# A change to a kernel

A Trainium2 kernel in Tile. Each change is traced through the code before it is run; then its result is given, and at the end why.

## The inputs

From the reference program:

~~~python
D_MODEL = 1024
BATCH = 1
SEQ = 256
DEPTH = 1
CHUNK = 64
QBLOCK = 128
SB_HEADS = 8
SB_HEAD_DIM = 64
SB_WIDTH = SB_HEADS * SB_HEAD_DIM
HG_HEADS = 8
HG_KDIM = 64
HG_VDIM = 64
HG_WIDTH = HG_HEADS * HG_KDIM
HG_VWIDTH = HG_HEADS * HG_VDIM
N_BRANCHES = 2
N_GROUPS = 4
EXPERTS_PER_GROUP = 4
N_EXPERTS = N_GROUPS * EXPERTS_PER_GROUP
TOP_K_INNER = 2
D_EXPERT = 512
IN_COLS = 3 * SB_WIDTH + 2 * HG_WIDTH + 2 * HG_VWIDTH + N_BRANCHES * D_MODEL
EPS = 1e-6
kernel_name = 'hybrid_stickbreak_hgrn2_hmoe'
_drawn_inputs = setup_inputs
def setup_inputs(seed: int = 0) -> dict:
    key = jax.random.key(seed)
    ks = jax.random.split(key, 17)
    f32 = jnp.float32
    def nrm(k, shape, scale):
        return jax.random.normal(k, shape, f32) * scale
    return {
        'x': nrm(ks[0], (BATCH, SEQ, D_MODEL), 1.0),
        'ln1_g': 1.0 + nrm(ks[1], (DEPTH, D_MODEL), 0.02),
        'w_in': nrm(ks[2], (DEPTH, D_MODEL, IN_COLS), D_MODEL ** -0.5),
        'w_branch_sb': nrm(ks[3], (DEPTH, SB_WIDTH, D_MODEL), SB_WIDTH ** -0.5),
        'w_branch_hg': nrm(ks[4], (DEPTH, HG_VWIDTH, D_MODEL), HG_VWIDTH ** -0.5),
        'hg_norm_g': 1.0 + nrm(ks[5], (DEPTH, HG_VWIDTH), 0.02),
        'hg_lb_logits': nrm(ks[6], (DEPTH + 1, HG_WIDTH), 0.1),
        'w_out': nrm(ks[7], (DEPTH, D_MODEL, D_MODEL), D_MODEL ** -0.5),
        'ln2_g': 1.0 + nrm(ks[8], (DEPTH, D_MODEL), 0.02),
        'w_router_group': nrm(ks[9], (DEPTH, D_MODEL, N_GROUPS), D_MODEL ** -0.5),
        'b_router_group': nrm(ks[10], (DEPTH, N_GROUPS), 0.01),
        'w_router_expert': nrm(ks[11], (DEPTH, D_MODEL, N_EXPERTS), D_MODEL ** -0.5),
        'b_router_expert': nrm(ks[12], (DEPTH, N_EXPERTS), 0.01),
        'w_exp_gate': nrm(ks[13], (DEPTH, N_EXPERTS, D_MODEL, D_EXPERT), D_MODEL ** -0.5),
        'w_exp_up': nrm(ks[14], (DEPTH, N_EXPERTS, D_MODEL, D_EXPERT), D_MODEL ** -0.5),
        'w_exp_down': nrm(ks[15], (DEPTH, N_EXPERTS, D_EXPERT, D_MODEL), D_EXPERT ** -0.5),
        'final_g': 1.0 + nrm(ks[16], (D_MODEL,), 0.02),
    }
def setup_inputs(seed=0):
    import zlib
    import numpy as np
    out = dict(_drawn_inputs(seed))
    spreads = {}
    factors = {'hg_norm_g': 5.07,
     'hg_lb_logits': 3.515,
     'ln2_g': 3.441,
     'b_router_group': 5.835,
     'b_router_expert': 6.584,
     'final_g': 2.864}
    for name, (base, spread) in spreads.items():
        noise = np.random.default_rng([zlib.crc32(name.encode()), seed]).standard_normal(out[name].shape)
        drawn = base * np.exp(spread * noise) if base else spread * noise
        out[name] = __import__('jax').numpy.asarray(drawn.astype(out[name].dtype))
    for name, factor in factors.items():
        out[name] = (out[name] * factor).astype(out[name].dtype)
    return out
~~~

## The kernel

This version passes the check below. Parts that the changes do not touch are left out, as marked.

~~~python
import contextlib
from contextlib import ExitStack
import concourse.bass as bass
import concourse.tile as tile
from concourse import mybir
from concourse.masks import make_identity
from concourse._compat import with_exitstack
F32 = mybir.dt.float32
F32R = mybir.dt.float32r
BF16 = mybir.dt.bfloat16
I32 = mybir.dt.int32
AF = mybir.ActivationFunctionType
ALU = mybir.AluOpType
AX = mybir.AxisListType
PSUM = bass.MemoryType.PSUM
P = 128
NTOK = 256
D = 1024
KT = D // P
NE = 16
DE = 512
CAP = 64
EPS = 1e-6
THRESH = CAP
@with_exitstack
def hybrid_kernel(ctx: ExitStack, tc: tile.TileContext, x, ln1_g, w_in, w_bsb, w_bhg, hg_norm_g,
                  hg_lb, w_out, ln2_g, w_rg, b_rg, w_re, b_re, w_gate, w_up, w_down, final_g, out):
    nc = tc.nc
    cp = ctx.enter_context(tc.tile_pool(name="cp", bufs=1))
    bp = ctx.enter_context(tc.tile_pool(name="bp", bufs=1, reuse_waits="tile"))
    ps = ctx.enter_context(tc.tile_pool(name="ps", bufs=1, space=PSUM, reuse_waits="tile"))
# ... lines 32 to 38 left out
    def nosync(ins, after):
        tc.add_manual_dep(ins, after.name, mybir.DependencyInfo(
            mybir.DependencyClass.NoSync, mybir.DependencyReason.DATA), reason="table order")
    def act_set(name):
        ld = nc.scalar.preload_act_table_set(name).ins
        for i in special + barrier:
            nosync(ld, i)
        special.clear()
        barrier[:] = [ld]
    def act(out_, in_, func, **kw):
        i = nc.scalar.activation(out_, in_, func, **kw)
        if func in (AF.Exp, AF.Ln, AF.Sigmoid, AF.Silu):
            for b in barrier:
                nosync(i.ins, b)
            special.append(i.ins)
        return i
    EXPLN, SIGM, SILU = "natural_log_exp_and_others", "sigmoid_and_others", "silu_and_others"
    ctx.enter_context(tc.manual_schedule(engines={mybir.EngineType.PE}))
    def blk(tag, shape, dt=F32, name=None):
        return bp.tile([P] + list(shape), dt, name=name or tag, tag=tag)
    act_set(EXPLN)
    x2 = blk("x", [2, D], name="x2")
    xv = x.rearrange("(t p) d -> p t d", p=P)
    for t in range(2):
        nc.sync.dma_start(x2[:, t], xv[:, t])
    rowt = blk("w0", [2, P], name="rowt")
    rowa, rows = rowt[0:8, 0], rowt[0:20, 1]
    nc.scalar.dma_start(rowa, ln1_g.rearrange("(k p) -> k p", p=P))
    nc.scalar.dma_start(rows[0:8], hg_lb.rearrange("r (k p) -> (r k) p", p=P))
    nc.scalar.dma_start(rows[8:12], hg_norm_g.rearrange("(k p) -> k p", p=P))
    nc.scalar.dma_start(rows[12:20], ln2_g.rearrange("(k p) -> k p", p=P))
    ident = cp.tile([P, P], F32, name="ident")
    make_identity(nc, ident)
    epst = cp.tile([P, 1], F32, name="epst")
    nc.vector.memset(epst, EPS)
    LV = [1, 2, 4, 8, 16, 32, 64]
    cst = blk("cst", [2048], name="cst")
    m02 = cst[:, 0:384]
    trineg, negone, bones = (cst[:, 384 + P * i:384 + P * (i + 1)] for i in range(3))
    tro = cp.tile([P, 2, P], F32R, name="tro")
    trir, oner = tro[:, 0], tro[:, 1]
    idr = trir
    bone2 = cst[:, 768:770]
    lmask = cst[:, 896:896 + 64 * len(LV)].rearrange("p (l n) -> p l n", n=64)
    nc.gpsimd.memset(m02, 1.0)
    for c0 in (0, 256):
# ... lines 85 to 87 left out
    nc.gpsimd.affine_select(trineg, trineg, [[-1, P]], ALU.is_ge, 0.0, base=0, channel_multiplier=1)
    nc.vector.memset(negone, -1.0)
    nc.vector.tensor_copy(oner, negone)
    nc.vector.tensor_copy(trir, trineg)
    nc.vector.memset(bones, 0.0)
# ... lines 93 to 104 left out
    iota1 = cp.tile([P, CAP], F32, name="iota1")
    nc.gpsimd.iota(iota1, [[1, CAP]], base=1, channel_multiplier=0,
                   allow_small_or_imprecise_dtypes=True)
    trib = cp.tile([P, P], BF16, name="trib")
    nc.gpsimd.memset(trib, 1.0)
    nc.gpsimd.affine_select(trib, trib, [[1, P]], ALU.is_gt, 0.0, base=0, channel_multiplier=-1)
    oneb = cp.tile([P, P], BF16, name="oneb")
    nc.vector.memset(oneb, 1.0)
    ltri = cp.tile([P, 4, 4], F32, name="ltri")
    nc.gpsimd.memset(ltri, 1.0)
    nc.gpsimd.affine_select(ltri, ltri, [[1, 4], [-1, 4]], ALU.is_gt, 0.0, base=0, channel_multiplier=0)
    def warm(n, tag):
        pw = ps.tile([P, P], F32, name="warm%d" % warm.n, tag=tag)
        warm.n += 1
        for i in range(n):
            nc.tensor.matmul(pw, ident, ident, start=True, stop=True)
    warm.n = 0
    warm(8, "A1")
    g1c = cp.tile([P, 8], F32, name="g1c")
    cols = cp.tile([P, 20], F32, name="cols")
    pcol = ps.tile([P, 32], F32, name="pcol", tag="D0")
    nc.tensor.transpose(pcol[:, 0:8], rowa, ident[:8, :8])
    marks = {"g1c": nc.vector.tensor_copy(g1c, pcol[:, 0:8]).ins}
    warm(5, "A1")
    def rms_scale(dst, ss, n, nm):
        v = cp.tile(list(ss.shape), F32, name="v_" + nm)
        y = cp.tile(list(ss.shape), F32, name="y_" + nm)
        act(y, ss, AF.Ln, bias=epst, scale=1.0 / n)
        nc.vector.tensor_scalar(v, ss, -0.5 / n, -0.5 * EPS, ALU.mult, ALU.add)
        act(y, y, AF.Exp, scale=-0.5)
        nc.vector.tensor_scalar(v, y, y, v, ALU.mult, ALU.mult)
        nc.vector.tensor_scalar(dst, v, 1.5, y, ALU.add, ALU.mult)
    ring = ["r%d" % i for i in range(3)]
    state = {"n": 0, "tags": list(ring)}
    def load(src, shape, tag=None, parts=1):
        tags = state["tags"]
        load.n += 1
        if tag is None:
            tag = tags[state["n"] % len(tags)]
            state["n"] += 1
        w = blk(tag, shape, name="wt%d" % load.n)
        if parts == 1:
            nc.sync.dma_start(w, src)
        return w
    load.n = 0
    def split(raw, shape, k, pieces=1, pool=()):
        split.n += 1
        h = blk("sh%d" % (split.n % 2), shape, F32R, name="h%s" % k)
        l = blk("sl%d" % (split.n % 2), shape, F32R, name="l%s" % k)
        n = shape[0] // pieces
        for i in range(pieces):
            sl = slice(i * n, i * n + n)
            if pieces == 4 and i >= 2:
                nc.vector.tensor_copy(h[:, sl], raw[:, sl])
            else:
                marks["split"] = act(h[:, sl], raw[:, sl], AF.Copy).ins
            low = (nc.gpsimd if i in pool else nc.vector).tensor_sub(l[:, sl], raw[:, sl], h[:, sl].bitcast(F32))
        marks["low"] = low.ins
        return h, l
    split.n = 0
    def mm3(dst, pairs):
        n = len(pairs)
        for i, ((ah, al), (bh, bl)) in enumerate(pairs):
            nc.tensor.matmul(dst, ah, bh, start=i == 0, stop=False)
            nc.tensor.matmul(dst, ah, bl, start=False, stop=False)
            nc.tensor.matmul(dst, al, bh, start=False, stop=i == n - 1)
    wv = w_in.rearrange("(k p) c -> p k c", p=P)
    COLS = [8, 9, 6, 7, 12, 13, 0, 2, 1, 3]
    WIDE = [4, 10, 14, 16, 18, 20]
    NCH = len(COLS)
    NUN = NCH + 2 * len(WIDE)
    chunks = {}
    def pre(n):
        if NCH <= n < NUN:
            c, kh = WIDE[(n - NCH) // 2], (n - NCH) % 2
            raw = load(wv[:, 4 * kh:4 * kh + 4, c * 256:c * 256 + 512], [4, 512])
            chunks[n] = split(raw, [4, 512], "p%d_%d" % (c, kh), pieces=2)
        elif n < NCH:
            c = COLS[n]
            raw = load(wv[:, :, c * 256:(c + 1) * 256], [KT, 256])
            chunks[n] = split(raw, [KT, 256], "p%d" % c, **({"pieces": 4, "pool": (0, 1, 3)} if n == 0 else {"pieces": 2}))
    hTH = blk("tH", [KT, NTOK], F32R, "hTH")
    hTL = blk("tL", [KT, NTOK], F32R, "hTL")
    xn = blk("m0", [2, D], name="xn")
    ss1 = cp.tile([P, 2], F32, name="ss1")
    marks["xn"] = marks["g1c"]
    for t in range(2):
        with tc.issue_after(marks["xn"]):
            act(xn[:, t], x2[:, t], AF.Square, accum_out=ss1[:, t:t + 1])
            rms_scale(ss1[:, t:t + 1], ss1[:, t:t + 1], D, "n1%d" % t)
            marks["xn"] = nc.vector.tensor_scalar_mul(xn[:, t], x2[:, t], ss1[:, t:t + 1]).ins
    with tc.issue_after(marks["xn"]):
        pre(0)
    pts = [ps.tile([P, 2, NTOK], F32, name="pt%d" % k2, tag=["B0", "B1", "C0", "C1"][k2]) for k2 in range(4)]
    for t in range(2):
        for k in range(KT):
            nc.tensor.transpose(pts[k // 2][:, k % 2, t * P:(t + 1) * P], xn[:, t, k * P:(k + 1) * P], ident)
    for k2 in range(4):
        for k in (2 * k2, 2 * k2 + 1):
            marks["hT"] = act(hTH[:, k], pts[k2][:, k % 2], AF.Copy, scale=g1c[:, k:k + 1]).ins
        for k in (2 * k2, 2 * k2 + 1):
            marks["hL"] = nc.vector.scalar_tensor_tensor(hTL[:, k], pts[k2][:, k % 2], g1c[:, k:k + 1],
                                                         hTH[:, k].bitcast(F32), ALU.mult, ALU.subtract).ins
    gsb = blk("gs", [2, D], name="gsb")
    ghg = blk("gh", [2, D], name="ghg")
    qkT = blk("m0", [2, 4, NTOK], name="qkT")
    vv = blk("m1", [2, 2, 512], name="vv")
    QZ = blk("m2", [4, 2, NTOK], name="QZ")
    kf = blk("m3", [2, 4, NTOK], name="kf")
    kS, fE = kf[:, 0], kf[:, 1]
    esg = blk("m4", [2, 4, NTOK], name="esg")
    sgt = esg[:, 1]
    qk0 = esg[:, 0]
    with tc.issue_after(marks["low"]):
        nc.gpsimd.memset(QZ, 0.0)
    qs = blk("m5", [4, NTOK], name="qs")
    ngc, g2c = cols[:, 8:12], cols[:, 12:20]
    lb = cp.tile([P, 4], F32, name="lb")
    oml = cp.tile([P, 4], F32, name="oml")
    def vectors():
        pcol = ps.tile([P, 32], F32, name="pcol2", tag="D0")
        nc.tensor.transpose(pcol[:, 0:20], rows, ident[:20, :20])
        nc.vector.tensor_copy(cols, pcol[:, 0:20])
        lbm = cp.tile([P, 4], F32, name="lbm")
        nc.vector.tensor_max(lbm, cols[:, 0:4], cols[:, 4:8])
        lbe = cp.tile([P, 2, 4], F32, name="lbe")
# ... lines 231 to 235 left out
        nc.vector.tensor_mul(lb, lbe[:, 0], lbm)
        nc.vector.tensor_scalar(oml, lb, -1.0, 1.0, ALU.mult, ALU.add)
        nc.vector.tensor_scalar_mul(ngc, ngc, -0.5)
    pps = {}
    def wide(n, t):
        g, kh = (n - NCH) // 2, (n - NCH) % 2
        wh, wl = chunks[n]
        if kh == 0:
            pps[g, t] = ps.tile([P, 512], F32, name="pv%d_%d" % (g, t), tag="A%d" % t)
        pp = pps[g, t]
        sl = slice(t * P, (t + 1) * P)
        for k in range(4):
            hh, hl = hTH[:, 4 * kh + k, sl], hTL[:, 4 * kh + k, sl]
            nc.tensor.matmul(pp, hh, wh[:, k], start=kh == k == 0, stop=False)
            nc.tensor.matmul(pp, hh, wl[:, k], start=False, stop=False)
            nc.tensor.matmul(pp, hl, wh[:, k], start=False, stop=kh == 1 and k == 3)
        return pp
    def half(n, m):
        wh, wl = chunks[n]
        if m == 0:
            pps[n] = ps.tile([P, 2, 256], F32, name="pp%d" % n, tag="A%d" % (n % 2))
        pp = pps[n]
        if n == 0:
            for i, (w, h) in enumerate(((wh, hTH), (wh, hTL), (wl, hTH))) if m == 0 else ():
                for k in range(KT):
                    for j in range(2):
                        nc.tensor.matmul(pp[:, j], w[:, k, j * P:j * P + P], h[:, k], start=i == k == j == 0,
                                         stop=i == 2 and k == KT - 1, skip_group_check=True)
            return pp
        sl = slice(m * P, (m + 1) * P)
        mm3(pp[:, m], [((wh[:, k, sl], wl[:, k, sl]), (hTH[:, k], hTL[:, k])) for k in range(KT)])
        return pp
    def ev_f(i, pp):
        sl = slice(2 * i, 2 * i + 2)
        act(fE[:, sl], pp, AF.Sigmoid)
        for j in range(2 * i, 2 * i + 2):
            nc.vector.tensor_scalar(fE[:, j], fE[:, j], oml[:, j:j + 1], lb[:, j:j + 1], ALU.mult, ALU.add)
        nc.vector.tensor_scalar(kS[:, sl], fE[:, sl], -1.0, 1.0, ALU.mult, ALU.add)
    def ev_q(i, pp):
        sl = slice(2 * i, 2 * i + 2)
        act(qs[:, sl], pp, AF.Sigmoid)
        nc.vector.tensor_mul(qs[:, sl], qs[:, sl], pp)
        nc.gpsimd.tensor_mul(qk0[:, sl], qs[:, sl], kS[:, sl])
        for h in range(2):
            r = slice(h * 64, h * 64 + 64)
            nc.vector.tensor_mul(QZ[r, sl, h], qs[r, sl], fE[r, sl])
    def ev_g(i, pp):
        sl = slice(2 * i, 2 * i + 2)
        act(sgt[:, sl], pp, AF.Sigmoid)
        for j in range(2):
            nc.vector.scalar_tensor_tensor(sgt[:, 2 * i + j], pp[:, j], ngc[:, 2 * i + j:2 * i + j + 1],
                                           sgt[:, 2 * i + j], ALU.mult, ALU.mult)
    at = blk("m6", [2, 8, P], name="at")
    m7 = blk("m7", [2, 1024], name="m7")
    ax = m7[:, 0].rearrange("p (h n) -> p h n", h=8)
    dg = cp.tile([P, 2, 8], F32, name="dg")
    E = {1: fE.rearrange("p a n -> p (a n)")}
    ebuf = m7[:, 1]
    def diag():
        pd = ps.tile([P, 2, 4, 2], F32, name="pd", tag="C0")
        for t in range(2):
            for hp in range(4):
                nc.tensor.matmul(pd[:, t, hp], qk0[:, hp, t * P:(t + 1) * P], bone2, start=True, stop=True)
        nc.vector.tensor_copy(dg, pd.rearrange("p t a b -> p t (a b)"))
        for t in range(2):
            nc.gpsimd.tensor_mul(at[:, t], ident[:, None, :].to_broadcast([P, 8, P]),
                                 dg[:, t, :, None].to_broadcast([P, 8, P]))
    def level(i):
        B = LV[i]
        n = 64 // B
        for t in range(2):
            pl = ps.tile([P, 4, 2, 64], F32, name="pl%d_%d" % (i, t), tag="C%d" % t)
            for hp in range(4):
                rv = QZ[:, hp, :, t * P:(t + 1) * P].rearrange("p h (n two b) -> p h n two b", two=2, b=B)
                nc.tensor.matmul(pl[:, hp], kS[:, hp, t * P:(t + 1) * P], rv[:, :, :, 1, :],
                                 start=True, stop=True)
            av = at[:, t].rearrange("p h (n two b) -> p h n two b", two=2, b=B)[:, :, :, 1, :]
            nc.vector.copy_predicated(
                av,
                lmask[:, i].bitcast(I32).rearrange("p (n b) -> p n b", b=B)[:, None].to_broadcast([P, 8, n, B]),
                pl.rearrange("p a h (n b) -> p (a h) n b", b=B))
        nb = 256 // B // 2
        ev = E[B].rearrange("p (n two) -> p n two", two=2)
        kv = kS.rearrange("p a (n two b) -> p (a n) two b", two=2, b=B)[:, :, 0, :]
        marks["pool"] = nc.gpsimd.tensor_mul(kv, kv, ev[:, :, 1:2].to_broadcast([P, 4 * nb, B])).ins
        for h in range(2):
            r = slice(h * 64, h * 64 + 64)
            qv = QZ[r, :, h].rearrange("p a (n two b) -> p a n two b", two=2, b=B)[:, :, :, 1, :]
            e4 = E[B][r].rearrange("p (a n two) -> p a n two", a=4, two=2)[:, :, :, 0:1]
            nc.gpsimd.tensor_mul(qv, qv, e4.to_broadcast([64, 4, nb, B]))
        if B < 64:
            sz = 4 * nb
            E[2 * B] = ebuf[:, 1024 - 2 * sz:1024 - sz]
            nc.gpsimd.tensor_mul(E[2 * B], ev[:, :, 0], ev[:, :, 1])
    def cross():
        for g in range(2):
            pl = ps.tile([P, 2, 2, P], F32, name="px%d" % g, tag="C%d" % g)
            for j in range(2):
                hp = 2 * g + j
                nc.tensor.matmul(pl[:, j], kS[:, hp, 0:P], QZ[:, hp, :, P:256], start=True, stop=True)
            nc.vector.tensor_copy(ax[:, 4 * g:4 * g + 4], pl.rearrange("p a h n -> p (a h) n"))
    yhgs = []
    ysb = blk("ys", [2, 4, NTOK], F32R, "ysb")
    osb = blk("m5", [2, 4, NTOK], name="osb")
    pos, pms = {}, {}
    def hg_o(g):
        po = pos[g] = ps.tile([P, 2, NTOK], F32, name="po%d" % g, tag="C%d" % g)
        for j in range(2):
            hp = 2 * g + j
            for vt, src, c0, st, en in ((0, lambda hd: at[:, 0, hd], 0, True, True),
                                        (1, lambda hd: at[:, 1, hd], P, True, False),
                                        (0, lambda hd: ax[:, hd], P, False, True)):
                for h in range(2):
                    hd = 2 * hp + h
                    nc.tensor.matmul(po[h * 64:h * 64 + 64, j, c0:c0 + P], vv[:, 1, vt, hd * 64:hd * 64 + 64],
                                     src(hd), start=st, stop=en)
        s = slice(2 * g, 2 * g + 2)
        act(osb[:, 0, s], po, AF.Copy)
        nc.gpsimd.tensor_mul(osb[:, 1, s], osb[:, 0, s], osb[:, 0, s])
    def hg_m(g):
        s = slice(2 * g, 2 * g + 2)
        pm = ps.tile([P, 2, NTOK], F32, name="pm%d" % g, tag="B%d" % g)
        nc.tensor.matmul(pm, bones, osb[:, 1, s], start=True, stop=True)
        if not yhgs:
            yhgs.append([blk(tg, [4, NTOK], F32R, "yhg" + tg) for tg in ("yha", "yhb")])
        yhg = yhgs[0]
        rs, o = osb[:, 1, s], osb[:, 0, s]
        act(rs, pm, AF.Ln, bias=epst)
        act(rs, rs, AF.Exp, scale=-0.5)
        nt = blk("w%d" % g, [2, NTOK], name="nt%d" % g)
        act(nt, rs, AF.Square)
        nc.vector.scalar_tensor_tensor(nt, pm, EPS, nt, ALU.add, ALU.mult)
        nc.vector.scalar_tensor_tensor(rs, nt, -3.0, rs, ALU.add, ALU.mult)
        nc.gpsimd.tensor_mul(o, o, rs)
        nc.gpsimd.tensor_mul(o, o, sgt[:, s])
    def hg_y(g):
        s = slice(2 * g, 2 * g + 2)
        yhg, o = yhgs[0], osb[:, 0, s]
        act(yhg[0][:, s], o, AF.Copy)
        marks["dve"] = nc.vector.tensor_sub(yhg[1][:, s], o, yhg[0][:, s].bitcast(F32)).ins
    wks, us, zs = {}, {}, {}
    def sb_z(hp):
        wk = wks[hp] = blk("w%d" % (hp % 2), [2, 2, 384], name="sbw%d" % hp)
        us[hp] = [blk("yh" + "ab"[h], [2, 384], F32R, name="sbu%d%d" % (hp, h)) for h in range(2)]
        for h in range(2):
            zs[hp, h] = ps.tile([P, 384], F32, name="z%d_%d" % (hp, h), tag="B%d" % h)
        for k0, q0, c0 in ((0, 0, 0), (P, P, 256)):
            for h in range(2):
                r = slice(h * 64, h * 64 + 64)
                nc.tensor.matmul(zs[hp, h][:, c0:c0 + 256 - q0], qkT[r, 1, hp, k0:k0 + P], qkT[r, 0, hp, q0:],
                                 start=k0 == 0, stop=False, skip_group_check=True)
        for h in range(2):
            u, z = wk[:, h, 0], zs[hp, h]
            uh, ul = us[hp][h][:, 0], us[hp][h][:, 1]
            act(u, z, AF.Abs)
            act(u, u, AF.Exp, scale=-1.0)
            act(u, u, AF.Ln, bias=1.0)
            nc.vector.scalar_tensor_tensor(u, z, 0.0, u, ALU.max, ALU.add)
            for c0 in (0, 256):
                nc.gpsimd.affine_select(u[:, c0:c0 + P], u[:, c0:c0 + P], [[1, P]], ALU.is_gt, 0.0,
                                        base=0, channel_multiplier=-1)
            act(uh, u, AF.Copy)
            nc.vector.tensor_sub(ul, u, uh.bitcast(F32))
    def sb_t(hp):
        for h in range(2):
            z = zs[hp, h]
            for i in range(2):
                u = us[hp][h][:, i]
                nc.tensor.matmul(z, trir, u, start=False, stop=False, skip_group_check=True)
                nc.tensor.matmul(z[:, 128:256], oner, u[:, 256:384], start=False, stop=i == 1,
                                 skip_group_check=True)
        for h in range(2):
            a, z = wks[hp][:, h, 1], zs[hp, h]
            act(a, z, AF.Exp)
            for c0 in (0, 256):
                nc.gpsimd.affine_select(a[:, c0:c0 + P], a[:, c0:c0 + P], [[1, P]], ALU.is_gt, 0.0,
                                        base=0, channel_multiplier=-1)
    def sb_av(hp):
        py = ps.tile([P, NTOK], F32, name="py%d" % hp, tag="D0")
        for kt, q0, c0, st in ((0, 0, 0, True), (1, P, 256, False)):
            for h in range(2):
                hd = 2 * hp + h
                nc.tensor.matmul(py[h * 64:h * 64 + 64, q0:256], vv[:, 0, kt, hd * 64:hd * 64 + 64],
                                 wks[hp][:, h, 1, c0:c0 + 256 - q0], start=st, stop=not st,
                                 skip_group_check=True)
        act(ysb[:, 0, hp], py, AF.Copy)
        nc.vector.tensor_sub(ysb[:, 1, hp], py, ysb[:, 0, hp].bitcast(F32))
    tasks = {(0, 0): [vectors], (4, 1): [diag], (5, 0): [lambda: level(0)], (6, 0): [lambda: level(1)], (7, 0): [lambda: level(2)],
             (8, 0): [lambda: sb_z(0)], (8, 1): [lambda: level(3)], (9, 0): [lambda: sb_t(0)],
             (9, 1): [lambda: level(4)], (10, 0): [lambda: sb_z(1)], (10, 1): [lambda: level(5)],
             (11, 0): [lambda: sb_t(1)], (11, 1): [lambda: level(6)],
             (12, 0): [lambda: sb_av(0), lambda: sb_av(1), lambda: sb_z(2)], (12, 1): [cross], (13, 0): [lambda: sb_t(2)],
             (13, 1): [lambda: sb_z(3)], (14, 0): [lambda: sb_av(2)], (14, 1): [lambda: sb_t(3)],
             (15, 0): [lambda: hg_o(0)], (15, 1): [lambda: sb_av(3), lambda: hg_o(1)],
             (16, 0): [lambda: hg_m(0)], (16, 1): [lambda: hg_m(1)],
             (17, 1): [lambda: hg_y(0)], (18, 1): [lambda: hg_y(1)]}
    SIG0 = 18
    for n in range(NUN):
        if n == 0:
            with tc.issue_after(marks["hT"]), tc.issue_after(marks["hL"]):
                pre(1)
        else:
            pre(n + 1)
        if n == 6:
            act_set(EXPLN)
        if n == SIG0:
            act_set(SIGM)
        if n >= SIG0:
            c, t = divmod(n - SIG0, 2)
            gq = gsb[:, t, 512 * c:512 * c + 512]
            act(gq, gq, AF.Sigmoid)
        for m in range(2):
            if n >= NCH:
                pp = wide(n, m)
                g, kh = (n - NCH) // 2, (n - NCH) % 2
                if kh == 0:
                    pass
                elif g < 2:
                    nc.vector.tensor_copy(vv[:, g, m], pp)
                else:
                    gt = gsb if g < 4 else ghg
                    act(gt[:, m, 512 * (g % 2):512 * (g % 2) + 512], pp, AF.Copy if n < SIG0 else AF.Sigmoid)
            else:
                pp = half(n, m)
            if m == 1 and n < NCH:
                i = n % 2
                if n == 0:
                    act_set(SIGM)
                if n < 2:
                    ev_f(i, pp)
                elif n < 4:
                    ev_q(i, pp)
                elif n < 6:
                    ev_g(i, pp)
                else:
                    sl = slice(2 * (n // 8), 2 * (n // 8) + 2)
                    if i == 0:
                        nc.vector.tensor_scalar_mul(qkT[:, 0, sl], pp, 0.125)
                    else:
                        act(qkT[:, 1, sl], pp, AF.Copy)
            for t in tasks.get((n, m), ()):
                with tc.issue_after(marks["split"]) if n > 16 else contextlib.nullcontext():
                    t()
    wr = cp.tile([P, KT, 20], F32, name="wr")
    br = cp.tile([P, 20], F32, name="br")
    with tc.issue_after(marks["pool"]):
        nc.gpsimd.dma_start(wr[:, :, 0:4], w_rg.rearrange("(k p) e -> p k e", p=P))
        nc.gpsimd.dma_start(wr[:, :, 4:20], w_re.rearrange("(k p) e -> p k e", p=P))
        nc.gpsimd.dma_start(br[:, 0:4], b_rg.unsqueeze(0).to_broadcast([P, 4]))
        nc.gpsimd.dma_start(br[:, 4:20], b_re.unsqueeze(0).to_broadcast([P, 16]))
    with tc.issue_after(marks["dve"]):
        nc.vector.tensor_tensor(wr, wr, g2c[:, :, None].to_broadcast([P, KT, 20]), ALU.mult)
    mH = blk("tH", [KT, NTOK], F32R, "mH")
    mL = blk("tL", [KT, NTOK], F32R, "mL")
    wbv = [w.rearrange("(k p) c -> p k c", p=P) for w in (w_bsb, w_bhg)]
    wov = w_out.rearrange("(k p) c -> p k c", p=P)
    post = {}
    V = nc.vector
    def pre2(n):
        if n < 4:
            raw = load(wbv[n // 2][:, :, (n % 2) * 512:(n % 2) * 512 + 512], [4, 512])
            post[n] = split(raw, [4, 512], "b%d" % n, pieces=2)
        elif n < 8:
            kh, c = divmod(n - 4, 2)
            if n == 4:
                state["tags"], state["n"] = ["m0", "m2", "m3", "m6"], 0
            raw = load(wov[:, 4 * kh:4 * kh + 4, c * 512:(c + 1) * 512], [4, 512])
            if n == 7:
                h = blk("ys", [4, 512], F32R, "ho3")
                l = [blk(tg, [2, 512], F32R, "lo3" + tg) for tg in ("yha", "yhb")]
                for i in range(2):
                    sl = slice(2 * i, 2 * i + 2)
                    act(h[:, sl], raw[:, sl], AF.Copy)
                    nc.gpsimd.tensor_sub(l[i], raw[:, sl], h[:, sl].bitcast(F32))
                post[n] = [h[:, k] for k in range(4)], [l[k // 2][:, k % 2] for k in range(4)]
            else:
                h, l = split(raw, [4, 512], "o%d" % (n - 4), pieces=2, pool=(1,) if n < 6 else ())
                post[n] = [h[:, k] for k in range(4)], [l[:, k] for k in range(4)]
    rtag = state["n"] + 4
    pre2(0)
    def project(n, t):
        b = n // 2
        y = ([ysb[:, 0], ysb[:, 1]], yhgs[0])[b]
        wh, wl = post[n]
        pb = ps.tile([P, 512], F32, name="pb%d_%d" % (n, t), tag="A%d" % t)
        sl = slice(t * P, t * P + P)
        for k in range(4):
            nc.tensor.matmul(pb, y[0][:, k, sl], wh[:, k], start=k == 0, stop=False)
            nc.tensor.matmul(pb, y[0][:, k, sl], wl[:, k], start=False, stop=False)
            nc.tensor.matmul(pb, y[1][:, k, sl], wh[:, k], start=False, stop=k == 3)
        return pb
    def merge(n, t, pb):
        b, c = divmod(n, 2)
        cs = slice(512 * c, 512 * c + 512)
        gt = (gsb, ghg)[b][:, t, cs]
        V.tensor_mul(gt, gt, pb)
        if b == 1:
            marks["mg"] = V.tensor_add(gt, gt, gsb[:, t, cs]).ins
    ptm = {}
    def m_tr(c, t):
        for k in range(4):
            if t == 0 and k % 2 == 0:
                ptm[c, k // 2] = ps.tile([P, 2, NTOK], F32, name="ptm%d%d" % (c, k // 2), tag="BC"[c] + str(k // 2))
            nc.tensor.transpose(ptm[c, k // 2][:, k % 2, t * P:t * P + P],
                                ghg[:, t, (4 * c + k) * P:(4 * c + k) * P + P], ident)
    def m_split(c):
        for k2 in range(2):
            s = slice(4 * c + 2 * k2, 4 * c + 2 * k2 + 2)
            marks["mH"] = act(mH[:, s], ptm[c, k2], AF.Copy).ins
            marks["mL"] = V.tensor_sub(mL[:, s], ptm[c, k2], mH[:, s].bitcast(F32)).ins
    for n in range(4):
        if n < 3:
            pre2(n + 1)
        for t in range(2):
            pb = project(n, t)
            if n == 2 and t == 1:
                pre2(4)
            with tc.issue_after(marks["split"]) if n == 2 else contextlib.nullcontext():
                merge(n, t, pb)
            if n == 3 and t == 0:
                m_tr(0, 0)
                m_tr(0, 1)
                m_split(0)
    nc.gpsimd.tensor_copy(idr, ident)
    plg = ps.tile([P, 2, 32], F32, name="plg", tag="D0")
    ss2 = cp.tile([P, 2, 4], F32, name="ss2")
    xta = cp.tile([P, 2, P], F32, name="xta")
    xH = blk("gs", [2, D], F32R, "xH")
    xL = blk("gh", [2, D], F32R, "xL")
    def small(name, shape, dt=F32):
        return cp.tile([P] + shape, dt, name=name)
    def o_tr(c, t):
        ptr = ps.tile([P, 2, P], F32, name="ptr%d%d" % (c, t), tag="D1")
        for j in range(2):
            nc.tensor.transpose(ptr[:, j], x2[:, t, c * 256 + j * P:c * 256 + j * P + P], ident)
        with tc.high_priority():
            V.tensor_copy(xta, ptr)
    def o_lg(c, t):
        for j in range(2):
            nc.tensor.matmul(plg[:, t, 0:20], xta[:, j], wr[:, 2 * c + j],
                             start=(c == 0 and j == 0 and t == 0), stop=(c == 3 and j == 1),
                             skip_group_check=True)
    def o_ev(i, t, c0, c1, pp):
        cs = slice(c0, c1)
        V.tensor_add(x2[:, t, cs], x2[:, t, cs], pp)
        act(xL[:, t, cs], x2[:, t, cs], AF.Square, accum_out=ss2[:, t, i:i + 1])
        act(xH[:, t, cs], x2[:, t, cs], AF.Copy)
        nc.gpsimd.tensor_sub(xL[:, t, cs], x2[:, t, cs], xH[:, t, cs].bitcast(F32))
    sc = small("sc2", [2])
    sb3 = small("sb3", [2, 4])
# ... lines 586 to 592 left out
    def onehot(q, t):
        V.tensor_tensor(Sr[:, t * 256:t * 256 + 256].rearrange("p (e c) -> p e c", e=4),
                        iota1[:, None, :].to_broadcast([P, 4, CAP]),
                        posm[:, t, 4 * q:4 * q + 4, None].to_broadcast([P, 4, CAP]), ALU.is_equal)
    def rms_last(dst, ss, b, eng=None):
        eng = eng or V
        y, w = b[:, 2:3], b[:, 3:4]
        act(y, ss, AF.Ln, bias=b[:, 0:1], scale=1.0 / D)
        eng.tensor_scalar(w, ss, -0.5 / D, b[:, 1:2], ALU.mult, ALU.add)
        last = act(y, y, AF.Exp, scale=-0.5).ins
        eng.tensor_scalar(w, y, y, w, ALU.mult, ALU.mult)
        eng.tensor_scalar(dst, w, 1.5, y, ALU.add, ALU.mult)
        return last
    def rms_first(b, ss):
        V.tensor_scalar(b[:, 0:1], ss, 1.0 / D, EPS, ALU.mult, ALU.add)
        V.tensor_scalar_mul(b[:, 1:2], b[:, 0:1], -0.5)
    def route_rms(t, i, ss):
        rms_last(sc[:, t:t + 1], ss, sb3[:, t])
    def route_pre(t):
        rms_first(sb3[:, t], ss2[:, t, 0:1])
    def route_rank(t):
        l5, c, e = lg[:, t], cgt[:, t], ceq[:, t]
        V.scalar_tensor_tensor(l5.rearrange("p g e -> p (g e)"), plg[:, t, 0:20], sc[:, t:t + 1], br,
                               ALU.mult, ALU.add)
        li = l5[:, :, :, None].to_broadcast([P, 5, 4, 4])
        lj = l5[:, :, None, :].to_broadcast([P, 5, 4, 4])
        V.tensor_tensor(e, lj, li, ALU.is_equal)
        V.tensor_tensor(c, lj, li, ALU.is_gt)
        V.tensor_tensor(e, e, ltri[:, None].to_broadcast([P, 5, 4, 4]), ALU.mult)
        V.tensor_add(c, c, e)
        V.tensor_reduce(rank[:, t], c, AX.X, ALU.add)
        V.tensor_single_scalar(og[:, t], rank[:, t, 0], 0.0, ALU.is_equal)
        V.scalar_tensor_tensor(sel[:, t], rank[:, t, 1:5], 1.5, og[:, t, :, None].to_broadcast([P, 4, 4]),
                               ALU.is_lt, ALU.mult)
    def route_pos(t):
        if t == 0:
            prks.append(ps.tile([P, 3, NE], F32, name="prk", tag="C1"))
        prk = prks[0]
        if t == 0:
            nc.tensor.matmul(prk[:, 0], trib, self_[:, 0], start=True, stop=True)
        else:
            nc.tensor.matmul(prk[:, 1], oneb, self_[:, 0], start=True, stop=False)
            nc.tensor.matmul(prk[:, 1], trib, self_[:, 1], start=False, stop=True)
        V.scalar_tensor_tensor(posm[:, t], prk[:, t], 1.0, self_[:, t], ALU.add, ALU.mult)
    def gather0(t):
        for k in range(KT):
            for i, xx in enumerate((xH, xL)):
                nc.tensor.matmul(pgs[k // 2][:, k % 2], xx[:, t, k * P:k * P + P],
                                 Sr[:, t * 256:t * 256 + 256],
                                 start=(t == 0 and i == 0 and k % 2 == 0), stop=(t == 1 and i == 1),
                                 skip_group_check=True)
    act_set(EXPLN)
    pq = {}
    def o_mm(n, t, ks=range(4)):
        kh, c = divmod(n - 4, 2)
        wh, wl = post[n]
        if kh == 0 and ks[0] == 0:
            pq[c, t] = ps.tile([P, 512], F32, name="pq%d%d" % (c, t), tag="AB"[c] + str(t))
        sl = slice(t * P, t * P + P)
        for k in ks:
            a, b = mH[:, 4 * kh + k, sl], mL[:, 4 * kh + k, sl]
            nc.tensor.matmul(pq[c, t], a, wh[k], start=kh == k == 0, stop=False)
            nc.tensor.matmul(pq[c, t], a, wl[k], start=False, stop=False)
            nc.tensor.matmul(pq[c, t], b, wh[k], start=False, stop=kh == 1 and k == 3)
# ... lines 657 to 691 left out
    pgs = [ps.tile([P, 2, 256], F32, name="pg0_%d" % k2, tag=["A0", "A1", "C0", "B0"][k2]) for k2 in range(4)]
# ... lines 693 to 733 left out
    NP = NE // 2
    wts = {}
    def load_gu(p):
        for nm, w in (("g", w_gate), ("u", w_up)):
            if p == NP - 1 and nm == "u":
                load_gain()
            for kh in range(2):
                for j in range(2):
                    wts[nm, p, j, kh] = load(
                        w[2 * p + j].rearrange("(k p) f -> p k f", p=P)[:, 4 * kh:4 * kh + 4], [4, DE],
                        tag="x" if (nm, p, j, kh) == ("u", 0, 1, 1) else None)
# ... lines 745 to 768 left out
    def wtile():
        wtile.n += 1
        return "D%d" % (wtile.n % 2)
    wtile.n = 0
    def gather(q):
# ... lines 774 to 777 left out
        for k2 in range(KT // 2):
            pg = pgs[k2] if q == 0 else ps.tile([P, 2, 256], F32, name="pg%d_%d" % (q, k2), tag=wtile())
# ... lines 780 to 794 left out
    def prep(p):
        pw = ps.tile([P, 512], F32, name="pw%d" % p, tag=wtile())
        sv = [Sq[:, t * 256 + (p % 2) * P:t * 256 + (p % 2) * P + P] for t in range(2)]
        for t in range(2):
            nc.tensor.matmul(pw[:, 256:259], sv[t], caug[:, t, p], start=t == 0, stop=t == 1)
        for t in range(2):
            nc.tensor.transpose(pw[:, t * P:t * P + P], sv[t], ident)
        for j in range(2):
            V.tensor_copy(cwall[j * 64:j * 64 + 64, p, 0:1], pw[j * 64:j * 64 + 64, 256 + j:257 + j])
        V.tensor_copy(cwall[:, p, 1:2], pw[:, 258:259])
        act(STa[:, p % 2], pw[:, 0:256], AF.Copy)
    def gateup(p, nm, between=None):
        pt = ps.tile([P, DE], F32, name="p%s%d" % (nm, p), tag="A0" if nm == "g" else "A1")
        xg = xgs[p // 2][:, :, (p % 2) * P:(p % 2) * P + P]
        for k in range(KT):
            if k == KT // 2 and between:
                between()
            for j in range(2):
                nc.tensor.matmul(pt[j * 64:j * 64 + 64], xg[:, k, j * 64:j * 64 + 64],
                                 wts[nm, p, j, k // 4][:, k % 4], start=k == 0, stop=k == KT - 1)
        return pt
    def mid(p, pgt, put):
        act(abuf, pgt, AF.Silu, scale=cwall[:, p, 1:2])
        V.scalar_tensor_tensor(abuf, put, cwall[:, p, 1:2], abuf, ALU.mult, ALU.mult)
        pT = ps.tile([P, 4, P], F32, name="pT%d" % p, tag=wtile())
        for f in range(4):
            nc.tensor.transpose(pT[:, f], abuf[:, f * P:f * P + P], ident)
        V.tensor_copy(aT_, pT)
    def down(p, c0, c1, between=None):
        pd = ps.tile([P, c1 - c0], F32, name="pd%d_%d" % (p, c0), tag=wtile())
        dh, o = c0 // 512, c0 // 512 * 512
        for f in range(4):
            if f == 2 and between:
                between()
            for j in range(2):
                nc.tensor.matmul(pd[j * 64:j * 64 + 64], aT_[:, f, j * 64:j * 64 + 64],
                                 wts["d", p, j, dh][:, f, c0 - o:c1 - o], start=f == 0, stop=f == 3)
        return pd
    def weigh(p, pd, yh, c0, c1):
        act(yh[:, 0, c0:c1], pd, AF.Copy, scale=cwall[:, p, 0:1])
        V.scalar_tensor_tensor(yh[:, 1, c0:c1], pd, cwall[:, p, 0:1], yh[:, 0, c0:c1].bitcast(F32),
                               ALU.mult, ALU.subtract)
    def total(t, c0, c1):
        return py[2 * t + c0 // 512][:, c0 % 512:c0 % 512 + c1 - c0]
    def scatter(p, yh, c0, c1):
        for t in range(2):
            for hl in range(2):
                nc.tensor.matmul(total(t, c0, c1), STa[:, p % 2, t * P:t * P + P], yh[:, hl, c0:c1],
                                 start=False, stop=False, skip_group_check=True)
    def residual():
        for t in range(2):
            for dh in range(2):
                for i, xx in enumerate((xH, xL)):
                    nc.tensor.matmul(py[2 * t + dh], idr, xx[:, t, 512 * dh:512 * dh + 512],
                                     start=i == 0, stop=False, skip_group_check=True)
    gf = {}
    def load_gain():
        gf["g"] = blk("tL", [2, D], name="gfin")
        nc.sync.dma_start(gf["g"][0:1, 1], final_g.unsqueeze(0))
        gf["one"] = blk("m4", [P], name="onerow")
        V.memset(gf["one"], 1.0)
    def bcast_gain():
        for dh in range(2):
            ds = slice(dh * 512, dh * 512 + 512)
            pg = ps.tile([P, 512], F32, name="pgf%d" % dh, tag=wtile())
            nc.tensor.matmul(pg, gf["one"][0:1], gf["g"][0:1, 1, ds], start=True, stop=True)
            act(gf["g"][:, 0, ds], pg, AF.Copy)
    gather(0)
    py = [ps.tile([P, 512], F32, name="py_%d" % i, tag=["B0", "B1", "C0", "C1"][i]) for i in range(4)]
# ... lines 864 to 894 left out
    def fin_part(t, dh, src):
        ds = slice(dh * 512, dh * 512 + 512)
        y = src(t, dh * 512, dh * 512 + 512)
        act(junk[:, t, ds], y, AF.Square, accum_out=ss3[:, t, dh:dh + 1])
        if dh == 0:
            V.tensor_mul(sq[:, t, ds], y, gf["g"][:, 0, ds])
            rms_first(rb3[:, t], ss3[:, t, 0:1])
    def fin_rms(t):
        return rms_last(rs3[:, t:t + 1], ss3[:, t, 1:2], rb3[:, t], nc.gpsimd if t else V)
    def fin_out(t, src):
        r = rs3[:, t:t + 1]
        if t == 0:
            V.tensor_scalar_mul(sq[:, t, 0:512], sq[:, t, 0:512], r)
        else:
            act(sq[:, t, 0:512], sq[:, t, 0:512], AF.Copy, scale=r)
        nc.sync.dma_start(ov[:, t, 0:512], sq[:, t, 0:512])
        V.scalar_tensor_tensor(sq[:, t, 512:], src(t, 512, 1024), r, gf["g"][:, 0, 512:], ALU.mult, ALU.mult)
        nc.sync.dma_start(ov[:, t, 512:], sq[:, t, 512:])
    def fin(src):
        fin_part(0, 1, src)
        with tc.issue_after(fin_rms(0)):
            fin_part(1, 1, src)
            root = fin_rms(1)
        with tc.issue_after(root):
            for t in range(2):
                fin_out(t, src)
# ... lines 921 to 929 left out
    act(ylast, pd, AF.Copy, scale=cwall[:, p, 0:1])
# ... lines 931 to 934 left out
    with tc.If(over > THRESH):
# ... lines 936 to 943 left out
        for k in range(KT):
            pt = ps.tile([P, NTOK], F32, name="dpt%d" % k, tag="A%d" % (k % 2))
# ... lines 946 to 951 left out
        for e in range(NE):
# ... lines 953 to 957 left out
            for nm in "gu":
                for t in range(2):
                    pgu[nm, t] = ps.tile([P, DE], F32, name="d%s%d%d" % (nm, e, t),
# ... lines 961 to 969 left out
            for t in range(2):
                act(ad[:, t], pgu["g", t], AF.Silu)
                V.tensor_mul(ad[:, t], ad[:, t], pgu["u", t])
                pT = ps.tile([P, 4, P], F32, name="dT%d%d" % (e, t), tag="C%d" % t)
# ... lines 974 to 976 left out
            for dh in range(2):
                ds = slice(512 * dh, 512 * dh + 512)
                wdn = load(w_down[e].rearrange("(k p) d -> p k d", p=P)[:, :, ds], [4, 512])
                for t in range(2):
                    pd = ps.tile([P, 512], F32, name="dd%d%d%d" % (e, dh, t), tag="D%d" % t)
# ... lines 982 to 984 left out
        def whole(t, c0, c1):
            return yd[:, t, c0:c1]
# ... lines 987 to 989 left out
_INS = ['x', 'ln1_g', 'w_in', 'w_branch_sb', 'w_branch_hg', 'hg_norm_g', 'hg_lb_logits', 'w_out', 'ln2_g',
        'w_router_group', 'b_router_group', 'w_router_expert', 'b_router_expert',
        'w_exp_gate', 'w_exp_up', 'w_exp_down', 'final_g']
_OUTS = [((1, 256, 1024), 'float32')]
def kernel(**inputs):
# ... lines 995 to 1001 left out
    for name in _INS:
        a = _np.ascontiguousarray(inputs[name])
        arrays[f"in_{name}_dram"] = a
        args.append(nc.dram_tensor(f"in_{name}_dram", a.shape, _mybir.dt.from_np(a.dtype), kind="ExternalInput").ap())
    for i, (shape, dtype) in enumerate(_OUTS):
        dt = _mybir.dt.from_np(_np.dtype(dtype))
        args.append(nc.dram_tensor(f"out_{i}_dram", shape, dt, kind="ExternalOutput").ap())
# ... lines 1009 to 1014 left out
~~~

## The check

Each version is built for the chip and then run in the instruction-level simulator with its race detector on. The run must end, and the outputs must be finite and agree with the reference within bounds. A version can fail by a data race, a semaphore race, a deadlock, NaN or inf, wrong values, a read of memory that it has not written, or a refusal by the build. The simulator fills memory that was never written with NaN and refuses most reads of bytes that still belong to an earlier tile. Tile gives a tile its slot at its first write; tiles of one tag take their slots in the order in which the code first writes them, while other ready work may be reordered; a deadlock over slots is found when the kernel is built.

## Change 1, to the kernel above

~~~diff
--- before.py
+++ after.py
@@ -56,7 +56,6 @@
     ctx.enter_context(tc.manual_schedule(engines={mybir.EngineType.PE}))
     def blk(tag, shape, dt=F32, name=None):
         return bp.tile([P] + list(shape), dt, name=name or tag, tag=tag)
-    act_set(EXPLN)
     x2 = blk("x", [2, D], name="x2")
     xv = x.rearrange("(t p) d -> p t d", p=P)
     for t in range(2):
@@ -64,6 +63,7 @@
     rowt = blk("w0", [2, P], name="rowt")
     rowa, rows = rowt[0:8, 0], rowt[0:20, 1]
     nc.scalar.dma_start(rowa, ln1_g.rearrange("(k p) -> k p", p=P))
+    act_set(EXPLN)
     nc.scalar.dma_start(rows[0:8], hg_lb.rearrange("r (k p) -> (r k) p", p=P))
     nc.scalar.dma_start(rows[8:12], hg_norm_g.rearrange("(k p) -> k p", p=P))
     nc.scalar.dma_start(rows[12:20], ln2_g.rearrange("(k p) -> k p", p=P))
@@ -120,12 +120,17 @@
             nc.tensor.matmul(pw, ident, ident, start=True, stop=True)
     warm.n = 0
     warm(8, "A1")
+    pts = [ps.tile([P, 2, NTOK], F32, name="pt%d" % k2, tag=["B0", "B1", "C0", "C1"][k2]) for k2 in range(4)]
+    def x_tr(t):
+        for k in range(KT):
+            nc.tensor.transpose(pts[k // 2][:, k % 2, t * P:(t + 1) * P], x2[:, t, k * P:(k + 1) * P], ident)
+    x_tr(0)
     g1c = cp.tile([P, 8], F32, name="g1c")
     cols = cp.tile([P, 20], F32, name="cols")
     pcol = ps.tile([P, 32], F32, name="pcol", tag="D0")
     nc.tensor.transpose(pcol[:, 0:8], rowa, ident[:8, :8])
     marks = {"g1c": nc.vector.tensor_copy(g1c, pcol[:, 0:8]).ins}
-    warm(5, "A1")
+    x_tr(1)
     def rms_scale(dst, ss, n, nm):
         v = cp.tile(list(ss.shape), F32, name="v_" + nm)
         y = cp.tile(list(ss.shape), F32, name="y_" + nm)
@@ -154,7 +159,7 @@
         n = shape[0] // pieces
         for i in range(pieces):
             sl = slice(i * n, i * n + n)
-            if pieces == 4 and i >= 2:
+            if pieces == 4 and i < 2:
                 nc.vector.tensor_copy(h[:, sl], raw[:, sl])
             else:
                 marks["split"] = act(h[:, sl], raw[:, sl], AF.Copy).ins
@@ -181,30 +186,47 @@
             chunks[n] = split(raw, [4, 512], "p%d_%d" % (c, kh), pieces=2)
         elif n < NCH:
             c = COLS[n]
-            raw = load(wv[:, :, c * 256:(c + 1) * 256], [KT, 256])
+            raw = load(wv[:, :, c * 256:(c + 1) * 256], [KT, 256], parts=4 if n == 0 else 1)
+            for i in range(4 if n == 0 else 0):
+                nc.sync.dma_start(raw[:, 2 * i:2 * i + 2], wv[:, 2 * i:2 * i + 2, c * 256:(c + 1) * 256])
             chunks[n] = split(raw, [KT, 256], "p%d" % c, **({"pieces": 4, "pool": (0, 1, 3)} if n == 0 else {"pieces": 2}))
     hTH = blk("tH", [KT, NTOK], F32R, "hTH")
     hTL = blk("tL", [KT, NTOK], F32R, "hTL")
     xn = blk("m0", [2, D], name="xn")
     ss1 = cp.tile([P, 2], F32, name="ss1")
-    marks["xn"] = marks["g1c"]
-    for t in range(2):
-        with tc.issue_after(marks["xn"]):
-            act(xn[:, t], x2[:, t], AF.Square, accum_out=ss1[:, t:t + 1])
-            rms_scale(ss1[:, t:t + 1], ss1[:, t:t + 1], D, "n1%d" % t)
-            marks["xn"] = nc.vector.tensor_scalar_mul(xn[:, t], x2[:, t], ss1[:, t:t + 1]).ins
-    with tc.issue_after(marks["xn"]):
-        pre(0)
-    pts = [ps.tile([P, 2, NTOK], F32, name="pt%d" % k2, tag=["B0", "B1", "C0", "C1"][k2]) for k2 in range(4)]
-    for t in range(2):
-        for k in range(KT):
-            nc.tensor.transpose(pts[k // 2][:, k % 2, t * P:(t + 1) * P], xn[:, t, k * P:(k + 1) * P], ident)
-    for k2 in range(4):
+    fac = cst[:, 1344:1600]
+    def gain_h(k2):
         for k in (2 * k2, 2 * k2 + 1):
             marks["hT"] = act(hTH[:, k], pts[k2][:, k % 2], AF.Copy, scale=g1c[:, k:k + 1]).ins
+    def gain_l(k2):
         for k in (2 * k2, 2 * k2 + 1):
             marks["hL"] = nc.vector.scalar_tensor_tensor(hTL[:, k], pts[k2][:, k % 2], g1c[:, k:k + 1],
                                                          hTH[:, k].bitcast(F32), ALU.mult, ALU.subtract).ins
+    with tc.high_priority():
+        gain_h(0)
+        gain_h(1)
+    pre(0)
+    gain_l(0)
+    gain_h(2)
+    gain_l(1)
+    gain_h(3)
+    gain_l(2)
+    gain_l(3)
+    def factors():
+        with tc.issue_after(marks["hT"]):
+            for t in range(2):
+                act(xn[:, t], x2[:, t], AF.Square, accum_out=ss1[:, t:t + 1])
+            for t in range(2):
+                rms_scale(ss1[:, t:t + 1], ss1[:, t:t + 1], D, "n1%d" % t)
+    def spread():
+        pf = ps.tile([P, NTOK], F32, name="pf", tag="D1")
+        for t in range(2):
+            dt = xn[:, 0, t * P:t * P + P]
+            nc.vector.tensor_scalar(dt, ident, ss1[:, t:t + 1], -1.0, ALU.mult, ALU.mult)
+            nc.tensor.matmul(pf[:, t * P:t * P + P], negone, dt, start=True, stop=True)
+        nc.vector.tensor_copy(fac, pf)
+    factors()
+    facb = fac[:, None, :].to_broadcast([P, 2, NTOK])
     gsb = blk("gs", [2, D], name="gsb")
     ghg = blk("gh", [2, D], name="ghg")
     qkT = blk("m0", [2, 4, NTOK], name="qkT")
@@ -267,23 +289,27 @@
         return pp
     def ev_f(i, pp):
         sl = slice(2 * i, 2 * i + 2)
-        act(fE[:, sl], pp, AF.Sigmoid)
+        nc.vector.tensor_mul(fE[:, sl], pp, facb)
+        act(fE[:, sl], fE[:, sl], AF.Sigmoid)
         for j in range(2 * i, 2 * i + 2):
             nc.vector.tensor_scalar(fE[:, j], fE[:, j], oml[:, j:j + 1], lb[:, j:j + 1], ALU.mult, ALU.add)
         nc.vector.tensor_scalar(kS[:, sl], fE[:, sl], -1.0, 1.0, ALU.mult, ALU.add)
     def ev_q(i, pp):
         sl = slice(2 * i, 2 * i + 2)
-        act(qs[:, sl], pp, AF.Sigmoid)
-        nc.vector.tensor_mul(qs[:, sl], qs[:, sl], pp)
+        nc.vector.tensor_mul(qk0[:, sl], pp, facb)
+        act(qs[:, sl], qk0[:, sl], AF.Sigmoid)
+        nc.vector.tensor_mul(qs[:, sl], qs[:, sl], qk0[:, sl])
         nc.gpsimd.tensor_mul(qk0[:, sl], qs[:, sl], kS[:, sl])
         for h in range(2):
             r = slice(h * 64, h * 64 + 64)
             nc.vector.tensor_mul(QZ[r, sl, h], qs[r, sl], fE[r, sl])
     def ev_g(i, pp):
         sl = slice(2 * i, 2 * i + 2)
-        act(sgt[:, sl], pp, AF.Sigmoid)
+        gq = qs[:, sl]
+        nc.vector.tensor_mul(gq, pp, facb)
+        act(sgt[:, sl], gq, AF.Sigmoid)
         for j in range(2):
-            nc.vector.scalar_tensor_tensor(sgt[:, 2 * i + j], pp[:, j], ngc[:, 2 * i + j:2 * i + j + 1],
+            nc.vector.scalar_tensor_tensor(sgt[:, 2 * i + j], gq[:, j], ngc[:, 2 * i + j:2 * i + j + 1],
                                            sgt[:, 2 * i + j], ALU.mult, ALU.mult)
     at = blk("m6", [2, 8, P], name="at")
     m7 = blk("m7", [2, 1024], name="m7")
@@ -420,7 +446,7 @@
                                  skip_group_check=True)
         act(ysb[:, 0, hp], py, AF.Copy)
         nc.vector.tensor_sub(ysb[:, 1, hp], py, ysb[:, 0, hp].bitcast(F32))
-    tasks = {(0, 0): [vectors], (4, 1): [diag], (5, 0): [lambda: level(0)], (6, 0): [lambda: level(1)], (7, 0): [lambda: level(2)],
+    tasks = {(0, 0): [vectors], (1, 0): [spread], (4, 1): [diag], (5, 0): [lambda: level(0)], (6, 0): [lambda: level(1)], (7, 0): [lambda: level(2)],
              (8, 0): [lambda: sb_z(0)], (8, 1): [lambda: level(3)], (9, 0): [lambda: sb_t(0)],
              (9, 1): [lambda: level(4)], (10, 0): [lambda: sb_z(1)], (10, 1): [lambda: level(5)],
              (11, 0): [lambda: sb_t(1)], (11, 1): [lambda: level(6)],
@@ -451,10 +477,11 @@
                 if kh == 0:
                     pass
                 elif g < 2:
-                    nc.vector.tensor_copy(vv[:, g, m], pp)
+                    nc.vector.tensor_scalar_mul(vv[:, g, m], pp, ss1[:, m:m + 1])
                 else:
                     gt = gsb if g < 4 else ghg
-                    act(gt[:, m, 512 * (g % 2):512 * (g % 2) + 512], pp, AF.Copy if n < SIG0 else AF.Sigmoid)
+                    act(gt[:, m, 512 * (g % 2):512 * (g % 2) + 512], pp, AF.Copy if n < SIG0 else AF.Sigmoid,
+                        scale=ss1[:, m:m + 1])
             else:
                 pp = half(n, m)
             if m == 1 and n < NCH:
@@ -470,9 +497,9 @@
                 else:
                     sl = slice(2 * (n // 8), 2 * (n // 8) + 2)
                     if i == 0:
-                        nc.vector.tensor_scalar_mul(qkT[:, 0, sl], pp, 0.125)
+                        nc.vector.scalar_tensor_tensor(qkT[:, 0, sl], pp, 0.125, facb, ALU.mult, ALU.mult)
                     else:
-                        act(qkT[:, 1, sl], pp, AF.Copy)
+                        nc.vector.tensor_mul(qkT[:, 1, sl], pp, facb)
             for t in tasks.get((n, m), ()):
                 with tc.issue_after(marks["split"]) if n > 16 else contextlib.nullcontext():
                     t()
~~~

### Trace

1. The diff, hunk by hunk.
   - `act_set(EXPLN)` moves behind the first scalar-queue DMA.
   - `pts` (tags B0, B1, C0, C1) and `x_tr` move up. The transposes now read raw `x2`, and `warm(5, "A1")` goes.
   - `split` with four pieces: pieces 0 and 1 of `h` go to Vector, pieces 2 and 3 to Scalar.
   - `pre(0)` loads chunk 0 with four DMAs. The normalised `xn` goes. `gain_h` and `gain_l` build `hTH` and `hTL` from raw transposes.
   - New `fac = cst[:, 1344:1600]`, `factors` (writes `xn`, `ss1`) and `spread` (PSUM tag D1, writes `fac`), plus the view `facb`.
   - `ev_f`, `ev_q`, `ev_g` multiply by `facb`; `ev_g` uses `qs` as scratch.
   - `tasks` gains `(1, 0): [spread]`.
   - `wide` evictions scale by `ss1[:, m:m + 1]`; the `qkT` evictions multiply by `facb`.

2. `act_set` and the DMA. Does the table order suffer? At the moved call `special` is still empty, because no `act` has been traced. `marks` is not used by `act_set`. The Ln and Exp calls of `factors` come later and get an edge from the load through `for b in barrier: nosync(i.ins, b)`. The next switch, `act_set(SIGM)` at n == 0, m == 1, takes edges from all four of them. Closed.

3. Transposes. `x_tr(0)` writes `pts[k // 2][:, k % 2, 0:128]` for k = 0..7, and `x_tr(1)` the columns 128:256. The tile is [2, 256] fp32 = 2048 bytes, one bank. Does a reader see half a tile? Both calls are traced before `gain_h(0)`, so every read of `pts[k2][:, k % 2]` depends on both writes. `ident` is made before `warm(8, "A1")`, and `x2` is filled by `nc.sync.dma_start(x2[:, t], xv[:, t])`. Clearing of written-bits by a later transpose leaves data in place, as the Trainium skill's PSUM page states. Closed.

4. `gain_h` and `gain_l`. `g1c` is written by the copy from `pcol` before them. `gain_l(k2)` reads `hTH[:, k]` from `gain_h(k2)`, and each is traced after its partner: h0, h1, then l0, h2, l1, h3, l2, l3. Scalar and Vector may both want one bank of `pts`; Tile orders a same-bank pair. Every `scalar_tensor_tensor` has one PSUM tensor input. The last marks are `hT` for k = 7 and `hL` for k = 7, so `pre(1)` waits for both. Closed.

5. Chunk 0 load. `load(..., parts=4)` skips its own DMA because of `if parts == 1`. The loop writes `raw[:, 0:2]`, `[2:4]`, `[4:6]`, `[6:8]`, all of KT = 8. The split has n = 2 per piece. Piece 0 uses a Vector copy and a Pool subtraction; piece 2 a Scalar copy and a Vector subtraction; piece 3 Scalar and Pool. `marks["split"]` is set at pieces 2 and 3, and `marks["low"]` at piece 3. All operands are in SBUF, legal for Pool. Closed.

6. Algebra of the deferred norm. A token's factor multiplies the whole projection row. In `half` the output is [feature, token], so a factor along the free axis is right; in `wide` it is [token, feature], so `ss1[:, m:m + 1]` is right. In `spread`, `dt` is diag(−r) and `negone` is all −1, so out[m, n] = Σ (−1)(−r on the diagonal) = r[n]. Both matmuls write disjoint columns of one D1 bank, each a complete group. The values are right once `spread` has run.

7. `factors` and `xn`. Tag m0 goes to `xn`, then `qkT`. `qkT` is first written at n = 6, after the last access of `xn` in `spread` at n = 1. `rms_scale` rewrites `ss1` in place, having taken `v` and `y` from it first. Closed.

8. Who writes `fac` before its first read? `lmask` covers 896 to 896 + 64·7 = 1344, so `fac` begins exactly behind it and ends at 1600 of 2048. In the printed lines the earlier parts of `cst` are filled one by one: `m02`, `trineg`, `negone`, `bones`. No printed line before the diff's own `nc.vector.tensor_copy(fac, pf)` touches columns 1344:1600. Lines 93 to 104 are left out and are not relied on; no printed reader uses that range in the old version.

9. The loop by hand.
   - n = 0, m = 0: `half(0, 0)` issues all matmuls, then `tasks[(0, 0)]` runs `vectors` only.
   - n = 0, m = 1: `half(0, 1)` returns `pp`; `m == 1 and n < NCH` holds; `act_set(SIGM)`; then `if n < 2: ev_f(i, pp)` with i = 0. Its first line is `nc.vector.tensor_mul(fE[:, sl], pp, facb)`.
   - n = 1, m = 0: `half(1, 0)`, and only then `tasks[(1, 0)]` runs `spread`, which holds the only visible write of `fac`.
   So the read by `ev_f(0, ...)` is traced one step before the write.

10. Could Tile's reordering rescue it? Tile derives dependencies from the traced order. The read comes first, so the later copy into `fac` becomes a write after a read and must wait for `ev_f(0)`. No schedule lets the multiply see r. Is `vectors`, partly left out, able to write `fac`? The diff does not change it, and `fac` is a name the diff introduces, so nothing there can fill it under that name. `ev_f(1)` at n = 1, m = 1 and all later readers come after `spread` and are sound.

11. Consequence. `cst` already has its slot from the writes to its other parts, so the build need not object. In the simulator columns 1344:1600 hold the NaN fill: `pp * NaN` goes to `fE[:, 0:2]`, through the Sigmoid into `kS`, and on through the gated branch. This happens on every schedule.

12. The remaining hunks. `ev_q` uses `qk0` as scratch, consumed by the product before Pool overwrites `qk0`, traced in that order. `ev_g` overwrites `qs` at n = 4 and 5, after its last reads in `ev_q` at n = 2 and 3. `wide` evictions read `ss1`, finished long before n = 10. PE order: `spread` waits on Vector's `dt`, which waits on `ss1`; `ev_f(0)` waits on `half(0)`, already ahead of it. No cycle appears. `facb` is [P, 2, 256], matching `pp`, and each Vector instruction takes at most one PSUM tensor.

13. Weighing. One fault stands, certain on every schedule: the first `ev_f` reads `fac` before `spread` writes it. There is no race, since the order read-then-write is enforced. The event met first is a read of never-written bytes; a non-finite value follows from it, which makes NaN the neighbouring label. If an unseen line did fill those columns, wrong values would result instead. The forecast is a read of unwritten memory.

Verdict before the run: it reads memory that it has not written, or goes out of bounds (chance of passing: 3 in 100).

### Result

The version read memory that it had not written, or went out of bounds.

~~~text
RuntimeError: Attempt to read data for sbuf tensor cst_82 (id: 10) accessed memory that's uninitialized
~~~

## Trying a fix

Step 9 found this fault: `cst_82` in the message is `cst`, whose columns 1344:1600 are `fac`. The entry `(1, 0): [spread]` set it off. A repair has to trace `spread` before `ev_f(0, ...)`; task (0, 0), behind the matmuls of `half(0, 0)`, does that.

~~~diff
--- before.py
+++ after.py
@@ -447,5 +447,5 @@
         act(ysb[:, 0, hp], py, AF.Copy)
         nc.vector.tensor_sub(ysb[:, 1, hp], py, ysb[:, 0, hp].bitcast(F32))
-    tasks = {(0, 0): [vectors], (1, 0): [spread], (4, 1): [diag], (5, 0): [lambda: level(0)], (6, 0): [lambda: level(1)], (7, 0): [lambda: level(2)],
+    tasks = {(0, 0): [vectors, spread], (4, 1): [diag], (5, 0): [lambda: level(0)], (6, 0): [lambda: level(1)], (7, 0): [lambda: level(2)],
              (8, 0): [lambda: sb_z(0)], (8, 1): [lambda: level(3)], (9, 0): [lambda: sb_t(0)],
              (9, 1): [lambda: level(4)], (10, 0): [lambda: sb_z(1)], (10, 1): [lambda: level(5)],
~~~

With `spread` in task (0, 0), the copy into `fac` is traced before every reader of `facb`, so Tile makes `ev_f(0, ...)` wait for it. `ss1` is already traced in `factors`, and tag D1 has no earlier printed user. The matmuls of `spread` wait only on Vector work that needs no later matmul, so no cycle appears. What remains is a hidden second fault, such as a left-out line that changes `negone`, or rounding beyond the bounds. Chance of passing: 88 in 100.

The patched version passed the check.

The run confirms the cause: moving `spread` to task (0, 0) was the sole edit, and the check passed (not run on a chip). The patch cures the fault, since every printed reader of `facb` is now traced after the copy into `fac`. On the manually ordered TensorE queue, the matmuls of `half(1, 0)` now stand behind those of `spread`. No other printed place needs mending.

## Why change 1 failed

Tile takes dependencies from the order in which the code traces accesses, so a write has to be traced before every read that needs its bytes; traced later, it is ordered behind that read. Before the change the factor was already inside `hTH` and `hTL`, and the Sigmoid of `ev_f` read `pp` directly.

A chip would be harmed too: the code makes the multiply use whatever those columns held, so `fE[:, 0:2]` would get arbitrary factors (not run).

The trace in hindsight. The forecast was right. Step 9 decided it by walking the loop by hand, and step 10 ruled out a rescue by reordering; both hold. Step 8 set lines 93 to 104 aside, and step 10 treated the partly hidden `vectors` by name only; the message, with the pass of the patched version, shows that neither filled all of those columns before the read. Step 11's NaN path did not come first: the checker stopped at the read, as step 13 ranked it. Step 4 says too much of `pre(1)`: `tc.issue_after` orders only its Scalar work behind `hT` and its Vector work behind `hL`, not its load on the sync queue; the outcome did not turn on that. The hunks that steps 2 to 7 and 12 closed passed together in the patched version; none was run alone.

To carry over. When a change adds a value that is written at one place and read at others, compare the write with the first read of those bytes, in traced order: here the slot `(1, 0)` came after the eviction at n = 0, m = 1.
